# A change to a kernel

A Trainium2 kernel in raw Bass. Each change is traced through the code before it is run; then its result is given, and at the end why.

## The inputs

From the reference program:

~~~python
D_MODEL = 1024
BATCH = 1
SEQ = 1024
DEPTH = 2
HEAD_DIM = 64
A_HEADS = D_MODEL // 4 // HEAD_DIM
A_WIDTH = A_HEADS * HEAD_DIM
B_HEADS = D_MODEL // 2 // (2 * HEAD_DIM)
B_QK = B_HEADS * 2 * HEAD_DIM
B_V = B_HEADS * 2 * HEAD_DIM
C_WIDTH = D_MODEL // 4
MIX_WIDTH = A_WIDTH + B_V + C_WIDTH
IN_COLS = 3 * A_WIDTH + 2 * B_QK + B_V + 3 * C_WIDTH
SPLITS = (A_WIDTH, 2 * A_WIDTH, 3 * A_WIDTH,
          3 * A_WIDTH + B_QK, 3 * A_WIDTH + 2 * B_QK, 3 * A_WIDTH + 2 * B_QK + B_V,
          3 * A_WIDTH + 2 * B_QK + B_V + C_WIDTH, 3 * A_WIDTH + 2 * B_QK + B_V + 2 * C_WIDTH)
DILATED_PATTERNS = ((128, 1), (512, 4), (2048, 16))
Q_BLOCK = 128
CONV_WIDTH = 3
D_FF = ((8 * D_MODEL // 3 + 127) // 128) * 128
ROPE_THETA = 500000.0
ROPE_FRACTION = 4
NORM_EPS = 1e-6
SUBLN_EPS = 1e-5
kernel_name = "hybrid_dilated_diffattn_shortconv_block"
_drawn_inputs = setup_inputs
def setup_inputs(seed: int = 0) -> dict:
    key = jax.random.key(seed)
    ks = jax.random.split(key, 16)
    def nrm(k, shape, scale):
        return jax.random.normal(k, shape, jnp.float32) * scale
    return {
        "x": nrm(ks[0], (BATCH, SEQ, D_MODEL), 1.0),
        "positions": jnp.tile(jnp.arange(SEQ, dtype=jnp.int32)[None, :], (BATCH, 1)),
        "norm_mix_g": 1.0 + nrm(ks[1], (DEPTH, D_MODEL), 0.05),
        "w_in": nrm(ks[2], (DEPTH, D_MODEL, IN_COLS), D_MODEL ** -0.5),
        "lambda_q1": nrm(ks[3], (DEPTH, HEAD_DIM), 0.1),
        "lambda_k1": nrm(ks[4], (DEPTH, HEAD_DIM), 0.1),
        "lambda_q2": nrm(ks[5], (DEPTH, HEAD_DIM), 0.1),
        "lambda_k2": nrm(ks[6], (DEPTH, HEAD_DIM), 0.1),
        "subln_g": 1.0 + nrm(ks[7], (DEPTH, 2 * HEAD_DIM), 0.05),
        "conv_mix_w": nrm(ks[8], (DEPTH, CONV_WIDTH, C_WIDTH), CONV_WIDTH ** -0.5),
        "w_out": nrm(ks[9], (DEPTH, MIX_WIDTH, D_MODEL), MIX_WIDTH ** -0.5),
        "norm_ffn_g": 1.0 + nrm(ks[10], (DEPTH, D_MODEL), 0.05),
        "w_up": nrm(ks[11], (DEPTH, D_MODEL, 2 * D_FF), D_MODEL ** -0.5),
        "conv_ffn_w": nrm(ks[12], (DEPTH, CONV_WIDTH, D_FF), CONV_WIDTH ** -0.5),
        "w_down": nrm(ks[13], (DEPTH, D_FF, D_MODEL), D_FF ** -0.5),
        "final_g": 1.0 + nrm(ks[14], (D_MODEL,), 0.05),
    }
def setup_inputs(seed=0):
    import zlib
    import numpy as np
    out = dict(_drawn_inputs(seed))
    spreads = {}
    factors = {}
    for name, (base, spread) in spreads.items():
        noise = np.random.default_rng([zlib.crc32(name.encode()), seed]).standard_normal(out[name].shape)
        drawn = base * np.exp(spread * noise) if base else spread * noise
        out[name] = __import__('jax').numpy.asarray(drawn.astype(out[name].dtype))
    for name, factor in factors.items():
        out[name] = (out[name] * factor).astype(out[name].dtype)
    return out
~~~

## The kernel

This version passes the check below. Parts that the changes do not touch are left out, as marked.

~~~python
import math
from contextlib import ExitStack
import numpy as np
import concourse.bass as bass
import concourse.mybir as mybir
P = 128
D_MODEL = 1024
SEQ = 1024
DEPTH = 2
HEAD_DIM = 64
A_UNITS = D_MODEL // 4 // P
B_UNITS = D_MODEL // 2 // P
C_UNITS = D_MODEL // 4 // P
D_FF = ((8 * D_MODEL // 3 + 127) // 128) * 128
F_TILES = D_FF // P
KT = D_MODEL // P
QB = SEQ // P
HALF = 512
TAPS = 3
DILATED = ((128, 1), (512, 4), (2048, 16))
ROPE_DIMS = HEAD_DIM // 4
ROPE_THETA = 500000.0
CHUNKS = P // ROPE_DIMS
CHUNK = SEQ // CHUNKS
NORM_EPS, SUBLN_EPS = 1e-6, 1e-5
SCALE = HEAD_DIM ** -0.5
NEG = -1e30
MIX_UNITS = A_UNITS + B_UNITS + C_UNITS
LAYER_TILES = 4 * MIX_UNITS + 3 * F_TILES
TILES = DEPTH * LAYER_TILES
W_SLOTS = 2
DOWN_PAIRS = 3
ROTATE_Q_AT = ((), (0,), (1,), (2,), (3,), (), (), ())
ROTATE_K_AT = ((), (), (), (), (0,), (1,), (2,), (3,))
FILLED = 4
V_CONV_MIX = 0
V_CONV_FFN = V_CONV_MIX + TAPS * C_UNITS
V_NEG_LAM = V_CONV_FFN + TAPS * F_TILES
V_SUBLN_SCALED = V_NEG_LAM + 1
LAY = V_SUBLN_SCALED + 1
V_FFN_G, V_NEXT_G = LAY, LAY + KT
V_SUBLN = V_NEXT_G + KT
V_LAMBDA = V_SUBLN + 1
V_LAM_INIT = V_LAMBDA + 4
V_ONE_LESS = V_LAM_INIT + 1
NV = V_ONE_LESS + 1
TWO_PI = 2 * math.pi
TURN_A = 6.28125
TURN_B = float(np.float32(int((TWO_PI - TURN_A) * 2 ** 20) / 2 ** 20))
TURN_C = TWO_PI - TURN_A - TURN_B
ROUNDER = 1.5 * 2 ** 23
SIN_END = 3.1415925
class Seen:
    def __init__(self):
        self.count = {}
    def __call__(self, semaphore, n=1):
        self.count[semaphore] = self.count.get(semaphore, 0) + n
        return self.count[semaphore]
    def settle(self, engine):
        for semaphore, n in self.count.items():
            if n:
                engine.wait_ge(semaphore, n).then_inc(semaphore, -n)
                self.count[semaphore] = 0
def build(nc, x_t, positions, stream, vectors, first_g, rope, identity, causal, dilation, out_t):
    f32, f32r, bf16, i32 = (mybir.dt.float32, mybir.dt.float32r, mybir.dt.bfloat16, mybir.dt.int32)
    ALU, ACT = mybir.AluOpType, mybir.ActivationFunctionType
    ctx = ExitStack()
    with ctx:
        def sbuf(name, shape, dtype=f32):
            return ctx.enter_context(nc.sbuf_tensor(name, shape, dtype))
        def sem(name):
            return ctx.enter_context(nc.semaphore(name))
        h = sbuf("h", [P, KT, SEQ])
        x_hi = sbuf("x_hi", [P, KT, SEQ], f32r)
        x_lo = sbuf("x_lo", [P, KT, SEQ], f32r)
        stage = sbuf("stage", [P, W_SLOTS, D_MODEL])
        w_hi = sbuf("w_hi", [P, W_SLOTS, D_MODEL], f32r)
        w_lo = sbuf("w_lo", [P, W_SLOTS, D_MODEL], f32r)
        mix_hi = sbuf("mix_hi", [P, SEQ], f32r)
        mix_lo = sbuf("mix_lo", [P, SEQ], f32r)
        q_split = sbuf("q_split", [P, 2, SEQ], f32r)
        k_twice = sbuf("k_twice", [P, 2, SEQ], f32r)
        k_lo = sbuf("k_lo", [P, SEQ], f32r)
        v_cur = sbuf("v_cur", [P, QB, P])
        q_next, k_next = sbuf("q_next", [P, SEQ]), sbuf("k_next", [P, SEQ])
        v_next = sbuf("v_next", [P, SEQ])
        shuffled = v_next
        prob = sbuf("prob", [P, 2, 2, SEQ])
        heads = sbuf("heads", [P, QB, P])
        rstd_all = sbuf("rstd_all", [P, SEQ])
        padded = sbuf("padded", [P, TAPS - 1 + SEQ])
        cos_t, sin_t = sbuf("cos_t", [P, SEQ]), sbuf("sin_t", [P, SEQ])
        eye = sbuf("eye", [P, P])
        causal_mask = sbuf("causal_mask", [P, SEQ], bf16)
        dilated_mask = sbuf("dilated_mask", [P, SEQ])
        vec = sbuf("vec", [P, DEPTH, NV])
        lay = sbuf("lay", [P, LAY])
        neg_top = sbuf("neg_top", [P, 2, 2])
        total_share = sbuf("total_share", [P, 2, 2, 2])
        total, share = total_share[:, 0, :, :], total_share[:, 1, :, :]
        head_sums = sbuf("head_sums", [P, QB])
        factor = sbuf("factor", [P, 1])
        rs = sbuf("rs", [P, 3, QB])
        ps = ctx.enter_context(nc.psum_tensor("ps", [P, 8, HALF], f32))
        ones = heads[:, 2, :]
        gain = heads[:, 3, 0:KT]
        taps = heads[:, 4, 0:2 * TAPS]
        turn_by = heads[:, 5, 0:2]
        lam, lam_exp = heads[:, 6, 0:2 * DEPTH], heads[:, 7, 0:2 * DEPTH]
        squares = (q_next[:, :], k_next[:, :], v_next[:, :], v_cur[:, :, :].rearrange("p b d -> p (b d)"),
                   padded[:, TAPS - 1:], prob[:, 0, 1, :], prob[:, 1, 0, :], prob[:, 1, 1, :])
        diagonal = prob[:, 0, 0, :]
        second = (prob[:, 0, 0, :], prob[:, 0, 1, :], prob[:, 1, 0, :])
        gated = prob[:, 1, 1, :]
        place, angle, turns = (v_cur[:, n, :] for n in range(3))
        sine, cosine = heads[:, 0, :], heads[:, 1, :]
        def bank(b, n=1):
            return ps[:, b:b + n, :].rearrange("p b t -> p (b t)")
        PROJ, SCORE, TURNED, HEAD = 0, 2, 6, 7
        DOWN = SCORE
        turned_groups = (padded[:, TAPS - 1:TAPS - 1 + HALF], padded[:, TAPS - 1 + HALF:])
        def turned_bank(i, n):
            return PROJ + 1 if i >= QB // 2 and n % 2 else TURNED
        SPARE = SCORE + 2
        stage_full = [sem(f"stage_full{s}") for s in range(W_SLOTS)]
        stage_free = sem("stage_free")
        w_ready, w_free = sem("w_ready"), sem("w_free")
        pool_seq = sem("pool_seq")
        vectors_in, gain_in = sem("vectors_in"), sem("gain_in")
        eye_in, masks_in = sem("eye_in"), sem("masks_in")
# ... lines 131 to 133 left out
        dve_seq, act_seq = sem("dve_seq"), sem("act_seq")
        x_lo_ready = sem("x_lo_ready")
        half_done, half_free = sem("half_done"), sem("half_free")
        down_done, down_free = sem("down_done"), sem("down_free")
        mix_ready = sem("mix_ready")
# ... lines 139 to 154 left out
        turned_done, turned_out = sem("turned_done"), sem("turned_out")
# ... lines 156 to 185 left out
            def split(s):
                pool.wait_ge(stage_full[s], seen(stage_full[s], 16))
                pool.wait_ge(w_free, seen(w_free))
                pool.tensor_copy(w_hi[:, s, :], stage[:, s, :]).then_inc(pool_seq, 1)
                pool.wait_ge(pool_seq, seen(pool_seq))
                pool.tensor_tensor(w_lo[:, s, :], stage[:, s, :], w_hi[:, s, :].bitcast(f32), ALU.subtract)\
                    .then_inc(pool_seq, 1)
                pool.wait_ge(pool_seq, seen(pool_seq))
                pool.sem_inc(w_ready, 1)
                pool.sem_inc(stage_free, 1)
            def add_squares(m, other):
                pool.tensor_tensor(squares[m], squares[m], squares[other], ALU.add).then_inc(pool_seq, 1)
                pool.wait_ge(pool_seq, seen(pool_seq))
            def start_sums():
                for m in (0, 2, 4):
                    pool.wait_ge(squares_ready, seen(squares_ready, 2))
                    add_squares(m, m + 1)
            def end_sums():
                pool.wait_ge(squares_ready, seen(squares_ready, 2))
                add_squares(6, 7)
                add_squares(0, 2)
                pool.sem_inc(pairs_ready, 1)
            def sublayer(tiles, last=False):
                start_sums()
                split(1)
                end_sums()
                seen.settle(pool)
                with pool.Fori(0, (tiles - 2) // W_SLOTS):
                    for s in range(W_SLOTS):
                        split(s)
                    seen.settle(pool)
                if not last:
                    split(0)
# ... lines 219 to 230 left out
        def _(pe):
            seen = Seen()
            slot = [0]
            def next_slot():
                s = slot[0]
                slot[0] = (s + 1) % W_SLOTS
                return s
            def three_pass(out, slices, moving, start, stop):
                (s, w), (hi, lo) = slices, moving
                first = pe.matmul(out, w_hi[:, s, w], hi, start=start, stop=False)
                pe.matmul(out, w_hi[:, s, w], lo, start=False, stop=False)
                return first, pe.matmul(out, w_lo[:, s, w], hi, start=False, stop=stop)
            def project_half(s, n):
                t = slice(n * HALF, (n + 1) * HALF)
                if n == 0:
                    pe.wait_ge(w_ready, seen(w_ready))
                pe.wait_ge(half_free, seen(half_free))
                for k in range(KT):
                    begun, last = three_pass(bank(PROJ + n), (s, slice(k * P, (k + 1) * P)),
                                             (x_hi[:, k, t], x_lo[:, k, t]), k == 0, k == KT - 1)
                    if n == 0 and k == 0:
                        begun.then_inc(w_free, 1)
                last.then_inc(half_done, 1)
            def project():
                s = next_slot()
                for n in range(2):
                    project_half(s, n)
            def down(last=False):
                pairs = 2 if last else DOWN_PAIRS
                s = next_slot()
                pe.wait_ge(w_ready, seen(w_ready))
                pe.wait_ge(mix_ready, seen(mix_ready))
                if last:
                    pe.wait_ge(down_free, seen(down_free))
                for m in range(KT):
                    pe.wait_ge(down_free, seen(down_free))
                    for n in range(2):
                        t = slice(n * HALF, (n + 1) * HALF)
                        begun, ended = three_pass(bank(DOWN + 2 * (m % pairs) + n), (s, slice(m * P, (m + 1) * P)),
                                                  (mix_hi[:, t], mix_lo[:, t]), True, True)
                        if m == 0 and n == 0:
                            begun.then_inc(w_free, 1)
                    ended.then_inc(down_done, 1)
                if last:
                    pe.sem_inc(down_free, 1)
            def sum_squares():
                pe.wait_ge(partial_ready, seen(partial_ready))
                for b in range(QB):
                    last = pe.matmul(ps[:, HEAD, b:b + 1], squares[0][:, b * P:(b + 1) * P], ones[:, 0:1],
                                     start=True, stop=True)
                last.then_inc(sum_done, 1)
            def spread():
                pe.wait_ge(diag_ready, seen(diag_ready))
                for n in range(2):
                    last = pe.matmul(bank(SCORE + n), ones[:, :], diagonal[:, n * HALF:(n + 1) * HALF],
                                     start=True, stop=True)
                last.then_inc(spread_done, 1)
            def start_normed():
                slots = (next_slot(), next_slot())
                banks = (PROJ, SPARE)
                pe.wait_ge(half_free, seen(half_free, 2))
                for s, first_bank in zip(slots, banks):
                    pe.wait_ge(w_ready, seen(w_ready))
                    for k in range(KT):
                        w = slice(k * P, (k + 1) * P)
                        if s == slots[0]:
                            pe.wait_ge(x_hi_ready, seen(x_hi_ready))
                        for n in range(2):
                            t = slice(n * HALF, (n + 1) * HALF)
                            begun = pe.matmul(bank(first_bank + n), w_hi[:, s, w], x_hi[:, k, t],
                                              start=k == 0, stop=False)
                            if s == slots[0] and k == 0 and n == 0:
                                begun.then_inc(w_free, 1)
                            pe.matmul(bank(first_bank + n), w_lo[:, s, w], x_hi[:, k, t], start=False, stop=False)
                sum_squares()
                for s, first_bank in zip(slots, banks):
                    for k in range(KT):
                        w = slice(k * P, (k + 1) * P)
                        if s == slots[0]:
                            pe.wait_ge(x_lo_ready, seen(x_lo_ready))
                        for n in range(2):
                            last = pe.matmul(bank(first_bank + n), w_hi[:, s, w], x_lo[:, k, n * HALF:(n + 1) * HALF],
                                             start=False, stop=k == KT - 1)
                            if k == KT - 1:
                                last.then_inc(half_done, 1)
                            elif s == slots[1] and k == 0 and n == 0:
                                last.then_inc(w_free, 1)
                spread()
            def scores(i, j):
                if i == 0 and j == 1:
                    pe.wait_ge(cur_ready, seen(cur_ready))
                pe.wait_ge(score_free, seen(score_free))
                keys = (i + 1) * P
                rows, queries = slice(HEAD_DIM * j, HEAD_DIM * (j + 1)), slice(i * P, (i + 1) * P)
                for n in range(0, keys, HALF):
                    wide = min(HALF, keys - n)
                    out = ps[:, SCORE + 2 * j + n // HALF, 0:wide]
                    pe.matmul(out, q_split[:, j, queries], k_twice[:, j, n:n + wide], start=True, stop=False)
                    last = pe.matmul(out, q_split[rows, j, queries], k_lo[rows, n:n + wide], start=False, stop=True)
                last.then_inc(score_done, 1)
            def turn(source, blocks, to):
                for b in range(blocks):
                    last = pe.transpose(ps[:, to, b * P:(b + 1) * P], source[:, b * P:(b + 1) * P], eye[:, :])
                last.then_inc(turned_done, 1)
            def groups(i, dilated):
                return [(j, b, min(4, i + 1 - b)) for j in ((1, 0) if dilated else (0,)) for b in range(0, i + 1, 4)]
            def turn_group(i, dilated, n):
                j, b, blocks = groups(i, dilated)[n]
                if n == 0 or j != groups(i, dilated)[n - 1][0]:
                    pe.wait_ge(prob_ready, seen(prob_ready))
                turn(prob[:, i % 2, j, b * P:], blocks, turned_bank(i, n))
            def ahead(i):
                return 2 if i >= QB // 2 else 1
            def start_attend(i, dilated):
                for n in range(ahead(i)):
                    turn_group(i, dilated, n)
            def end_attend(i, dilated):
                todo = groups(i, dilated)
                pe.wait_ge(head_free, seen(head_free))
                for n, (j, b0, blocks) in enumerate(todo):
                    pe.wait_ge(turned_out, seen(turned_out))
                    if n + ahead(i) < len(todo) and ahead(i) == 1:
                        turn_group(i, dilated, n + 1)
                    for b in range(b0, b0 + blocks):
                        last = pe.matmul(ps[:, HEAD, j * P:(j + 1) * P], turned_groups[n % 2][:, (b - b0) * P:(b - b0 + 1) * P],
                                         v_cur[:, b, :], start=b == 0, stop=b == i)
                    if n + ahead(i) < len(todo) and ahead(i) == 2:
                        turn_group(i, dilated, n + 2)
                last.then_inc(head_done, 1)
            def turn_v():
                pe.wait_ge(v_ready, seen(v_ready))
                for b in range(QB):
                    last = pe.transpose(ps[:, TURNED + b // 4, (b % 4) * P:(b % 4 + 1) * P],
                                        v_next[:, b * P:(b + 1) * P], eye[:, :])
                last.then_inc(v_turned, 1)
            def turn_heads():
                pe.wait_ge(heads_ready, seen(heads_ready))
                for b in range(QB):
                    last = pe.transpose(ps[:, SCORE + b // 4, (b % 4) * P:(b % 4 + 1) * P], heads[:, b, :], eye[:, :])
                last.then_inc(heads_turned, 1)
            def unit(dilated):
                for i in range(QB):
                    if i < FILLED:
                        s = s if i % 2 else next_slot()
                        project_half(s, i % 2)
                    if i == 0:
                        turn_v()
                    scores(i, 1)
                    if i:
                        start_attend(i - 1, dilated)
                    scores(i, 0)
                    if i == 1:
                        pe.wait_ge(v_kept, seen(v_kept))
                    if i:
                        end_attend(i - 1, dilated)
                start_attend(QB - 1, dilated)
                end_attend(QB - 1, dilated)
                s = next_slot()
                project_half(s, 0)
                turn_heads()
                project_half(s, 1)
                down()
            pe.wait_ge(lam_ready, seen(lam_ready))
            pe.matmul(ps[:, TURNED, 0:2 * DEPTH], ones[:, :], lam[:, :], start=True, stop=True).then_inc(lam_summed, 1)
            pe.wait_ge(eye_in, 16)
            seen.settle(pe)
            with pe.Fori(0, DEPTH):
                start_normed()
                project()
                seen.settle(pe)
                with pe.Fori(0, A_UNITS):
                    unit(True)
                    seen.settle(pe)
                with pe.Fori(0, B_UNITS - 1):
                    unit(False)
                    seen.settle(pe)
                unit(False)
                for _ in range(3):
                    project()
                down()
                down(last=True)
                start_normed()
                project()
                project()
                down()
                seen.settle(pe)
                with pe.Fori(0, (F_TILES - 2) // 2):
                    for _ in range(2):
                        project()
                        project()
                        down()
                    seen.settle(pe)
                down(last=True)
                seen.settle(pe)
            sum_squares()
            spread()
        @block.scalar
        def _(act):
            seen = Seen()
            def square_tile(m, loaded):
                if loaded:
                    act.wait_ge(x_in[m], 16)
                else:
                    act.wait_ge(h_new, seen(h_new))
                act.activation(squares[m], h[:, m, :], ACT.Square).then_inc(squares_ready, 1)
            def head_tile(m):
                act.activation(x_hi[:, m, :], h[:, m, :], ACT.Copy, scale=gain[:, m:m + 1]).then_inc(act_seq, 1)
                act.wait_ge(act_seq, seen(act_seq))
                act.sem_inc(x_hi_ready, 1)
                act.sem_inc(x_hi_kept, 1)
            def prepare(loaded=False):
                for m in range(KT):
                    square_tile(m, loaded)
                    if KT // 2 <= m < KT - 1:
                        head_tile(m - KT // 2)
                for m in range(KT // 2 - 1, KT):
                    head_tile(m)
            def keep_rstd():
                act.wait_ge(spread_done, seen(spread_done))
                act.activation(rstd_all[:, :], bank(SCORE, 2), ACT.Copy).then_inc(rstd_ready, 1)
            def keep_turned(i, n, size):
                act.wait_ge(turned_done, seen(turned_done))
                act.activation(turned_groups[n % 2][:, 0:size], ps[:, turned_bank(i, n), 0:size], ACT.Copy)\
                   .then_inc(turned_out, 1)
            def keep_v():
                act.wait_ge(v_turned, seen(v_turned))
                act.activation(v_cur[:, :, :].rearrange("p b d -> p (b d)"), bank(TURNED, 2), ACT.Copy)\
                   .then_inc(v_kept, 1)
            def keep_next():
                low, high = slice(0, HEAD_DIM), slice(HEAD_DIM, P)
                for new, copies in ((q_next, ((low, q_split[low, 0, :]), (high, q_split[high, 1, :]))),
                                    (k_next, ((low, k_twice[low, 0, :]), (low, k_twice[high, 0, :]),
                                              (high, k_twice[low, 1, :]), (high, k_twice[high, 1, :])))):
                    act.wait_ge(next_ready, seen(next_ready))
                    for rows, out in copies:
                        act.activation(out, new[rows, :], ACT.Copy).then_inc(act_seq, 1)
                    act.wait_ge(act_seq, seen(act_seq, len(copies)))
                    act.sem_inc(next_kept, 1)
            def keep_head(i, dilated):
                act.wait_ge(head_done, seen(head_done))
                act.wait_ge(share_ready, seen(share_ready))
                if dilated:
                    for j in range(2):
                        dims = slice(HEAD_DIM * j, HEAD_DIM * (j + 1))
                        own = slice(j * P + dims.start, j * P + dims.stop)
                        act.activation(heads[:, i, dims], ps[:, HEAD, own], ACT.Copy, scale=share[:, i % 2, j:j + 1])\
                           .then_inc(act_seq, 1)
                        act.wait_ge(act_seq, seen(act_seq))
                else:
                    act.activation(heads[:, i, :], ps[:, HEAD, 0:P], ACT.Copy, scale=share[:, i % 2, 0:1])\
                       .then_inc(act_seq, 1)
# ... lines 482 to 486 left out
            def exps(i, j, dilated):
                scores = prob[:, i % 2, j, 0:(i + 1) * P]
                act.wait_ge(top_ready, seen(top_ready))
                act.activation(scores, scores, ACT.Exp, bias=neg_top[:, i % 2, j:j + 1], scale=-1.0,
                               accum_out=total[:, i % 2, j:j + 1]).then_inc(act_seq, 1)
                act.wait_ge(act_seq, seen(act_seq))
                if dilated:
                    act.sem_inc(prob_ready, 1)
                act.sem_inc(exp_done, 1)
            def keep_hi(source):
                act.wait_ge(value_ready, seen(value_ready))
                act.activation(mix_hi[:, :], source, ACT.Copy).then_inc(hi_ready, 1)
            def unit(dilated, next_attends=True):
                keep_v()
                exps(0, 1, dilated)
                exps(0, 0, dilated)
                for i in range(QB):
                    sizes = [min(4, i + 1 - b) for _ in range(2 if dilated else 1) for b in range(0, i + 1, 4)]
                    for n in range(max(2, len(sizes))):
                        if n < len(sizes):
                            keep_turned(i, n, sizes[n] * P)
                        if n < 2 and i + 1 < QB:
                            exps(i + 1, 1 - n, dilated)
                    act.wait_ge(turned_done, seen.count[turned_done]).then_inc(prob_free, 1)
                    keep_head(i, dilated)
                act.sem_inc(heads_ready if dilated else head_sums_ready, 1)
                if next_attends:
                    keep_next()
                act.wait_ge(heads_turned, seen(heads_turned))
                head_gain = 1.0 if dilated else lay[:, V_SUBLN_SCALED:V_SUBLN_SCALED + 1]
                act.activation(mix_hi[:, :], bank(SCORE, 2), ACT.Copy, scale=head_gain).then_inc(hi_ready, 1)
            def conv_center(out, tap):
                act.wait_ge(gate_ready, seen(gate_ready))
                act.activation(out, padded[:, TAPS - 1:], ACT.Copy, scale=tap).then_inc(gate_used, 1)
            def hidden(f):
                conv_center(k_next[:, :], taps[:, TAPS * (f % 2) + 2:TAPS * (f % 2) + 3])
                act.wait_ge(conv_ready, seen(conv_ready))
                act.activation(k_next[:, :], k_next[:, :], ACT.Silu).then_inc(silu_done, 1)
                keep_hi(k_next[:, :])
# ... lines 526 to 574 left out
        def _(dve):
            seen = Seen()
            def evacuate(n, out, first_bank=PROJ):
                t = slice(n * HALF, (n + 1) * HALF)
                dve.wait_ge(half_done, seen(half_done))
                dve.tensor_tensor(out[:, t], bank(first_bank + n), rstd_all[:, t], ALU.mult).then_inc(dve_seq, 1)
                dve.wait_ge(dve_seq, seen(dve_seq))
                if first_bank == PROJ:
                    dve.sem_inc(half_free, 1)
            def absorb():
                for m in range(KT):
                    dve.wait_ge(x_hi_kept, seen(x_hi_kept))
                    dve.scalar_tensor_tensor(x_lo[:, m, :], h[:, m, :], gain[:, m:m + 1], x_hi[:, m, :].bitcast(f32),
                                             ALU.mult, ALU.subtract).then_inc(dve_seq, 1)
                    dve.wait_ge(dve_seq, seen(dve_seq))
                    dve.sem_inc(x_lo_ready, 1)
            def add_down(m, pairs=DOWN_PAIRS):
                dve.wait_ge(down_done, seen(down_done))
                dve.tensor_tensor(h[:, m, :], bank(DOWN + 2 * (m % pairs), 2), h[:, m, :], ALU.add)\
                   .then_inc(dve_seq, 1)
                dve.wait_ge(dve_seq, seen(dve_seq))
                dve.sem_inc(down_free, 1)
            def add_last_down(layer, g):
                dve.tensor_copy(gain[:, :], vec[:, bass.ds(layer, 1), g:g + KT].rearrange("p o v -> p (o v)"))\
                   .then_inc(dve_seq, 1)
                dve.wait_ge(dve_seq, seen(dve_seq))
                for m in range(KT):
                    add_down(m, 2)
                    dve.sem_inc(h_new, 1)
# ... lines 604 to 606 left out
                dve.wait_ge(dve_seq, seen(dve_seq))
                dve.tensor_scalar(y.bitcast(i32), mean.bitcast(i32), 1, None, ALU.arith_shift_right)\
                   .then_inc(dve_seq, 1)
                dve.wait_ge(dve_seq, seen(dve_seq))
                dve.tensor_scalar(y.bitcast(i32), y.bitcast(i32), -1.0, float(0x5F3759DF), ALU.mult, ALU.add)\
                   .then_inc(dve_seq, 1)
                dve.wait_ge(dve_seq, seen(dve_seq))
                for _ in range(3):
                    dve.scalar_tensor_tensor(t, y, -0.5, y, ALU.mult, ALU.mult).then_inc(dve_seq, 1)
                    dve.wait_ge(dve_seq, seen(dve_seq))
                    dve.tensor_tensor(t, t, mean, ALU.mult).then_inc(dve_seq, 1)
                    dve.wait_ge(dve_seq, seen(dve_seq))
                    dve.scalar_tensor_tensor(y, t, 1.5, y, ALU.add, ALU.mult).then_inc(dve_seq, 1)
                    dve.wait_ge(dve_seq, seen(dve_seq))
                return y
            def start_norm():
                dve.memset(ones[:, :], 1.0).then_inc(dve_seq, 1)
                dve.wait_ge(dve_seq, seen(dve_seq))
                dve.wait_ge(pairs_ready, seen(pairs_ready))
                for m, other in ((4, 6), (0, 4)):
                    dve.tensor_tensor(squares[m], squares[m], squares[other], ALU.add).then_inc(dve_seq, 1)
                    dve.wait_ge(dve_seq, seen(dve_seq))
                dve.sem_inc(partial_ready, 1)
                dve.wait_ge(sum_done, seen(sum_done))
                y = rsqrt(ps[:, HEAD, 0:QB], D_MODEL, NORM_EPS)
                blocks = [P, QB, P]
                dve.tensor_tensor(diagonal.rearrange("p (b q) -> p b q", q=P),
                                  eye[:, :].unsqueeze(1).broadcast_to(blocks), y.unsqueeze(2).broadcast_to(blocks),
                                  ALU.mult).then_inc(dve_seq, 1)
                dve.wait_ge(dve_seq, seen(dve_seq))
                dve.sem_inc(diag_ready, 1)
                dve.wait_ge(rstd_ready, seen(rstd_ready))
            def rotate(x, steps=range(4)):
                swap = [p ^ (ROPE_DIMS // 2) for p in range(32)]
                for step in steps:
                    if step == 0:
                        dve.stream_shuffle(shuffled[:, :], x[:, :], swap).then_inc(dve_seq, 1)
                    elif step == 1:
                        dve.tensor_tensor(shuffled[:, :], shuffled[:, :], sin_t[:, :], ALU.mult).then_inc(dve_seq, 1)
                    elif step == 2:
                        dve.tensor_tensor(x[:, :], x[:, :], cos_t[:, :], ALU.mult).then_inc(dve_seq, 1)
                    else:
                        dve.tensor_tensor(x[:, :], x[:, :], shuffled[:, :], ALU.add).then_inc(dve_seq, 1)
                    dve.wait_ge(dve_seq, seen(dve_seq))
                    if step == 3:
                        dve.sem_inc(next_ready, 1)
            def split_next():
                low, high = slice(0, HEAD_DIM), slice(HEAD_DIM, P)
                for new, rests in ((q_next, ((low, q_split[low, 0, :], q_split[high, 0, :]),
                                             (high, q_split[high, 1, :], q_split[low, 1, :]))),
                                   (k_next, ((low, k_twice[low, 0, :], k_lo[low, :]),
                                             (high, k_twice[high, 1, :], k_lo[high, :])))):
                    dve.wait_ge(next_kept, seen(next_kept))
                    for rows, head, rest in rests:
                        dve.tensor_tensor(rest, new[rows, :], head.bitcast(f32), ALU.subtract).then_inc(dve_seq, 1)
                    dve.wait_ge(dve_seq, seen(dve_seq, len(rests)))
                dve.sem_inc(cur_ready, 1)
            def tops(i, dilated):
                keys, at = (i + 1) * P, i % 2
                mask = dilated_mask if dilated else causal_mask
                if i >= 2:
                    dve.wait_ge(prob_free, seen(prob_free))
                for j in (1, 0):
                    dve.wait_ge(score_done, seen(score_done))
                    dve.tensor_tensor_reduce(out=prob[:, at, j, 0:keys], in0=bank(SCORE + 2 * j, 2)[:, 0:keys],
                                             in1=mask[:, SEQ - keys:SEQ], scale=-SCALE,
                                             scalar=3e38, op0=ALU.add, op1=ALU.min,
                                             accum_out=neg_top[:, at, j:j + 1]).then_inc(dve_seq, 1)
                    dve.wait_ge(dve_seq, seen(dve_seq))
                    dve.sem_inc(top_ready, 1)
                    if i < QB - 1:
                        dve.sem_inc(score_free, 1)
            def invert(i):
                dve.wait_ge(exp_done, seen(exp_done, 2))
                dve.reciprocal(share[:, i % 2, :], total[:, i % 2, :]).then_inc(dve_seq, 1)
                dve.wait_ge(dve_seq, seen(dve_seq))
                dve.sem_inc(share_ready, 1)
            def subtract(i):
                keys, at = (i + 1) * P, i % 2
                p0, p1 = prob[:, at, 0, 0:keys], prob[:, at, 1, 0:keys]
                dve.scalar_tensor_tensor(factor[:, :], share[:, at, 1:2], lay[:, V_NEG_LAM:V_NEG_LAM + 1],
                                         total[:, at, 0:1], ALU.mult, ALU.mult).then_inc(dve_seq, 1)
                dve.wait_ge(dve_seq, seen(dve_seq))
                dve.scalar_tensor_tensor(p0, p1, factor[:, :], p0, ALU.mult, ALU.add).then_inc(dve_seq, 1)
                dve.wait_ge(dve_seq, seen(dve_seq))
                dve.sem_inc(prob_ready, 1)
            def keep_lo(source, gain=1.0):
                dve.wait_ge(hi_ready, seen(hi_ready))
                dve.scalar_tensor_tensor(mix_lo[:, :], source, gain, mix_hi[:, :].bitcast(f32),
                                         ALU.mult, ALU.subtract).then_inc(dve_seq, 1)
                dve.wait_ge(dve_seq, seen(dve_seq))
                dve.sem_inc(mix_ready, 1)
            def unit(dilated, next_attends=True):
                halves = [(x, n) for x in (q_next, k_next) for n in range(2)]
                for i in range(QB):
                    if i < FILLED:
                        x, n = halves[i]
                        evacuate(n, x)
                    tops(i, dilated)
                    if next_attends:
                        rotate(q_next, ROTATE_Q_AT[i])
                        rotate(k_next, ROTATE_K_AT[i])
                    invert(i)
                    if not dilated:
                        subtract(i)
                dve.wait_ge(prob_free, seen(prob_free, 2))
                if not dilated:
                    dve.wait_ge(head_sums_ready, seen(head_sums_ready))
                    y = rsqrt(head_sums[:, :], P, SUBLN_EPS)
                    for b in range(QB):
                        dve.tensor_scalar(heads[:, b, :], heads[:, b, :], y[:, b:b + 1], None, ALU.mult)\
                           .then_inc(dve_seq, 1)
                    dve.wait_ge(dve_seq, seen(dve_seq, QB))
                    dve.sem_inc(heads_ready, 1)
                if next_attends:
                    split_next()
                evacuate(0, v_next)
                if dilated:
                    keep_lo(bank(SCORE, 2))
                else:
                    keep_lo(bank(SCORE, 2), lay[:, V_SUBLN_SCALED:V_SUBLN_SCALED + 1])
                evacuate(1, v_next)
                for m in range(KT):
                    add_down(m)
                if next_attends:
                    dve.sem_inc(v_ready, 1)
                    dve.sem_inc(score_free, 2)
            def conv_taps(out, tap):
                dve.wait_ge(gate_used, seen(gate_used))
                for back in (1, 2):
                    dve.scalar_tensor_tensor(out[:, :], padded[:, TAPS - 1 - back:TAPS - 1 - back + SEQ],
                                             tap(TAPS - 1 - back), out[:, :], ALU.mult, ALU.add).then_inc(dve_seq, 1)
                    dve.wait_ge(dve_seq, seen(dve_seq))
            def hidden(f, down=True, up_bank=PROJ):
                for n in range(2):
                    evacuate(n, padded[:, TAPS - 1:])
                dve.sem_inc(gate_ready, 1)
                conv_taps(k_next, lambda j: taps[:, TAPS * (f % 2) + j:TAPS * (f % 2) + j + 1])
                dve.sem_inc(conv_ready, 1)
                for n in range(2):
                    evacuate(n, q_next, up_bank)
                if down:
                    for m in range(KT):
                        add_down(m)
                dve.wait_ge(silu_done, seen(silu_done))
                dve.tensor_tensor(k_next[:, :], k_next[:, :], q_next[:, :], ALU.mult).then_inc(dve_seq, 1)
                dve.wait_ge(dve_seq, seen(dve_seq))
                dve.sem_inc(value_ready, 1)
                keep_lo(k_next[:, :])
            dve.memset(ones[:, :], 1.0).then_inc(dve_seq, 1)
            dve.wait_ge(dve_seq, seen(dve_seq))
            dve.memset(padded[:, 0:TAPS - 1], 0.0).then_inc(dve_seq, 1)
            dve.wait_ge(dve_seq, seen(dve_seq))
            dve.memset(sin_t[:, :], 0.0).then_inc(dve_seq, 1)
            dve.wait_ge(dve_seq, seen(dve_seq))
            dve.memset(cos_t[:, :], 1.0).then_inc(dve_seq, 1)
            dve.wait_ge(dve_seq, seen(dve_seq))
            dve.sem_inc(tables_free, 1)
            dve.sem_inc(half_free, 2)
            dve.sem_inc(down_free, DOWN_PAIRS)
            dve.sem_inc(w_free, 1)
            dve.wait_ge(vectors_in, 16)
            for layer in range(DEPTH):
                for n in range(2):
                    c = V_LAMBDA + 2 * n
                    dve.tensor_tensor(lam[:, 2 * layer + n:2 * layer + n + 1], vec[:, layer, c:c + 1],
                                      vec[:, layer, c + 1:c + 2], ALU.mult).then_inc(dve_seq, 1)
                    dve.wait_ge(dve_seq, seen(dve_seq))
            dve.sem_inc(lam_ready, 1)
            dve.wait_ge(pos_in, 32)
            dve.tensor_copy(angle, place.bitcast(i32)).then_inc(dve_seq, 1)
            dve.wait_ge(dve_seq, seen(dve_seq))
            dve.tensor_scalar(angle, angle, turn_by[:, 0:1], None, ALU.mult).then_inc(dve_seq, 1)
            dve.wait_ge(dve_seq, seen(dve_seq))
            dve.tensor_scalar(turns, angle, 1 / TWO_PI, None, ALU.mult).then_inc(dve_seq, 1)
            dve.wait_ge(dve_seq, seen(dve_seq))
            dve.tensor_scalar(turns, turns, ROUNDER, None, ALU.add).then_inc(dve_seq, 1)
            dve.wait_ge(dve_seq, seen(dve_seq))
            dve.tensor_scalar(turns, turns, -ROUNDER, None, ALU.add).then_inc(dve_seq, 1)
            dve.wait_ge(dve_seq, seen(dve_seq))
            for part in (TURN_A, TURN_B, TURN_C):
                dve.scalar_tensor_tensor(angle, turns, -part, angle, ALU.mult, ALU.add).then_inc(dve_seq, 1)
                dve.wait_ge(dve_seq, seen(dve_seq))
            dve.tensor_scalar(angle, angle, -SIN_END, SIN_END, ALU.max, ALU.min).then_inc(dve_seq, 1)
            dve.wait_ge(dve_seq, seen(dve_seq))
            dve.tensor_scalar(turns, angle, -1.0, None, ALU.mult).then_inc(dve_seq, 1)
            dve.wait_ge(dve_seq, seen(dve_seq))
            dve.tensor_tensor(place, turns, angle, ALU.min).then_inc(dve_seq, 1)
            dve.wait_ge(dve_seq, seen(dve_seq))
            dve.tensor_scalar(place, place, math.pi / 2, None, ALU.add).then_inc(dve_seq, 1)
            dve.wait_ge(dve_seq, seen(dve_seq))
            dve.tensor_scalar(turns, angle, turn_by[:, 1:2], None, ALU.mult).then_inc(dve_seq, 1)
            dve.wait_ge(dve_seq, seen(dve_seq))
            dve.sem_inc(angle_ready, 1)
            dve.wait_ge(lam_exped, seen(lam_exped))
            for layer in range(DEPTH):
                c = slice(V_NEG_LAM, V_NEG_LAM + 1)
                dve.tensor_tensor(vec[:, layer, c], lam_exp[:, 2 * layer + 1:2 * layer + 2],
                                  lam_exp[:, 2 * layer:2 * layer + 1], ALU.subtract).then_inc(dve_seq, 1)
                dve.wait_ge(dve_seq, seen(dve_seq))
                dve.tensor_tensor(vec[:, layer, c], vec[:, layer, c],
# ... lines 808 to 814 left out
            with dve.Fori(0, DEPTH) as layer:
# ... lines 816 to 821 left out
                for out, first_bank in ((q_next, PROJ), (k_next, SPARE)):
                    for n in range(2):
                        evacuate(n, out, first_bank)
                dve.sem_inc(score_free, 2)
                dve.wait_ge(tables_in, 16 * 4)
# ... lines 827 to 830 left out
                for n in range(2):
                    evacuate(n, v_next)
                dve.sem_inc(v_ready, 1)
                seen.settle(dve)
# ... lines 835 to 841 left out
                def gate(c, x):
                    dve.tensor_tensor(padded[:, TAPS - 1:], c, x, ALU.mult).then_inc(dve_seq, 1)
                    dve.wait_ge(dve_seq, seen(dve_seq))
                    dve.sem_inc(gate_ready, 1)
                def convolve(u, b, c):
                    conv_taps(c, lambda j: lay[:, V_CONV_MIX + TAPS * u + j:V_CONV_MIX + TAPS * u + j + 1])
                    dve.tensor_tensor(gated, b, c, ALU.mult).then_inc(dve_seq, 1)
                    dve.wait_ge(dve_seq, seen(dve_seq))
                gate(k_next[:, :], v_next[:, :])
                evacuate(0, second[0])
                convolve(0, q_next[:, :], k_next[:, :])
                dve.sem_inc(value_ready, 1)
                evacuate(1, second[0])
                keep_lo(gated)
                for out in second[1:]:
                    for n in range(2):
                        evacuate(n, out)
                gate(second[1], second[2])
                convolve(1, second[0], second[1])
# ... lines 861 to 867 left out
                def load_taps(at, n):
                    dve.tensor_copy(taps[:, 0:TAPS * n], lay[:, bass.ds(at, TAPS * n)]).then_inc(dve_seq, 1)
                    dve.wait_ge(dve_seq, seen(dve_seq))
# ... lines 871 to 887 left out
def by_feature(a):
    return np.reshape(a, (-1, P)).T
def weight_stream(w_in, w_out, w_up, w_down):
    def projection(w, c):
        return w[:, c:c + P].reshape(KT, P, P).transpose(1, 0, 2).reshape(P, KT * P)
# ... lines 893 to 911 left out
def masks_by_distance():
    d = np.arange(P)[:, None] + SEQ - P - np.arange(SEQ)[None, :]
    held = sum(((d >= 0) & (d % step == 0) & (d <= window)).astype(np.float64) for window, step in DILATED)
    causal = np.where(d >= 0, 0.0, NEG)
    dilation = np.where(held > 0, np.log(np.maximum(held, 1)) / SCALE, NEG)
    return causal, dilation.astype(np.float32)
def kernel(x, positions, norm_mix_g, w_in, lambda_q1, lambda_k1, lambda_q2, lambda_k2, subln_g, conv_mix_w,
# ... lines 919 to 927 left out
    for layer in range(DEPTH):
        v = vectors[:, layer]
        v[:, V_FFN_G:V_FFN_G + KT] = by_feature(norm_ffn_g[layer])
        v[:, V_NEXT_G:V_NEXT_G + KT] = by_feature(norm_mix_g[layer + 1] if layer + 1 < DEPTH else final_g)
        for j in range(TAPS):
            v[:, V_CONV_MIX + j:V_CONV_FFN:TAPS] = by_feature(conv_mix_w[layer, j])
# ... lines 934 to 938 left out
        v[:, V_LAM_INIT], v[:, V_ONE_LESS] = lam_init, 1.0 - lam_init
    half = ROPE_DIMS // 2
    freq = (np.float32(ROPE_THETA) ** (-(np.arange(half, dtype=np.float32) * np.float32(2.0) / ROPE_DIMS)))
    rope = np.stack([np.tile(freq, 2), np.repeat([-1.0, 1.0], half)], axis=1).astype(np.float32)
    chunks = np.reshape(positions, (1, CHUNKS, CHUNK))
# ... lines 944 to 956 left out
    ins = [nc.dram_tensor(n, a.shape, mybir.dt.from_np(a.dtype), kind="ExternalInput").ap() for n, a in arrays.items()]
    out = nc.dram_tensor("out_t", (D_MODEL, SEQ), mybir.dt.float32, kind="ExternalOutput").ap()
# ... lines 959 to 962 left out
~~~

## The check

Each version is built for the chip and then run in the instruction-level simulator with its race detector on. The run must end, and the outputs must be finite and agree with the reference within bounds. A version can fail by a data race, a semaphore race, a deadlock, NaN or inf, wrong values, a read of memory that it has not written, or a refusal by the build. The simulator fills memory that was never written with NaN and refuses most reads of bytes that still belong to an earlier tile.

## Change 1, to the kernel above

~~~diff
--- before.py
+++ after.py
@@ -30,9 +30,9 @@
 TILES = DEPTH * LAYER_TILES
 W_SLOTS = 2
 DOWN_PAIRS = 3
-ROTATE_Q_AT = ((), (0,), (1,), (2,), (3,), (), (), ())
-ROTATE_K_AT = ((), (), (), (), (0,), (1,), (2,), (3,))
-FILLED = 4
+ROTATE_Q_AT = ((), (), (0, 1), (2,), (3,), (), (), ())
+ROTATE_K_AT = ((), (), (), (), (), (0,), (1, 2), (3,))
+FILLED_AT = (0, 1, 3, 4)
 V_CONV_MIX = 0
 V_CONV_FFN = V_CONV_MIX + TAPS * C_UNITS
 V_NEG_LAM = V_CONV_FFN + TAPS * F_TILES
@@ -370,18 +370,20 @@
                 last.then_inc(heads_turned, 1)
             def unit(dilated):
                 for i in range(QB):
-                    if i < FILLED:
-                        s = s if i % 2 else next_slot()
-                        project_half(s, i % 2)
                     if i == 0:
+                        s = next_slot()
+                        project_half(s, 0)
                         turn_v()
                     scores(i, 1)
-                    if i:
-                        start_attend(i - 1, dilated)
                     scores(i, 0)
+                    if i and i in FILLED_AT:
+                        half = FILLED_AT.index(i)
+                        s = s if half % 2 else next_slot()
+                        project_half(s, half % 2)
                     if i == 1:
                         pe.wait_ge(v_kept, seen(v_kept))
                     if i:
+                        start_attend(i - 1, dilated)
                         end_attend(i - 1, dilated)
                 start_attend(QB - 1, dilated)
                 end_attend(QB - 1, dilated)
@@ -699,16 +701,19 @@
             def unit(dilated, next_attends=True):
                 halves = [(x, n) for x in (q_next, k_next) for n in range(2)]
                 for i in range(QB):
-                    if i < FILLED:
-                        x, n = halves[i]
-                        evacuate(n, x)
                     tops(i, dilated)
                     if next_attends:
                         rotate(q_next, ROTATE_Q_AT[i])
                         rotate(k_next, ROTATE_K_AT[i])
+                    if i in FILLED_AT:
+                        x, n = halves[FILLED_AT.index(i)]
+                        if i >= QB // 2:
+                            evacuate(n, x)
                     invert(i)
                     if not dilated:
                         subtract(i)
+                    if i in FILLED_AT and i < QB // 2:
+                        evacuate(n, x)
                 dve.wait_ge(prob_free, seen(prob_free, 2))
                 if not dilated:
                     dve.wait_ge(head_sums_ready, seen(head_sums_ready))
~~~

### Trace

1. The diff, hunk by hunk.
   - Constants: `ROTATE_Q_AT` becomes steps 0 and 1 at i=2, 2 at i=3, 3 at i=4. `ROTATE_K_AT` becomes 0 at i=5, 1 and 2 at i=6, 3 at i=7. `FILLED = 4` becomes `FILLED_AT = (0, 1, 3, 4)`. Buffers: q_next, k_next, shuffled (= v_next).
   - PE `unit`: half 0 is projected at i=0, half 1 at i=1, half 2 at i=3 and half 3 at i=4. The last three come after `scores(i, 0)`. `start_attend(i - 1)` moves behind both scores, the projection and the v_kept wait. Banks 0 and 1 (PROJ), 2 to 5 (SCORE), 6 (TURNED); semaphores half_free, half_done, w_ready, w_free, prob_ready.
   - DVE `unit`: the evacuations move from before `tops` to the end of the trip for i=0, 1, 3, and to between `rotate` and `invert` for i=4. Semaphores half_done, half_free, share_ready, prob_ready.

2. Slots and half numbers. `half = FILLED_AT.index(i)` gives 1, 2, 3 at i=1, 3, 4, and `half % 2` gives 1, 0, 1. `next_slot()` runs at i=0 and at half 2, so a unit still takes two slots here, then one for v and one for `down`. `s` is bound at i=0. The w_ready wait in `project_half` stands under `n == 0` and runs twice. The weight order is unchanged. Closed.

3. Does half_free let the PE overwrite an unread PROJ bank in `project_half`? Two credits stand at unit entry: each earlier half projected into PROJ has been evacuated, and the first two came from `dve.sem_inc(half_free, 2)`. Halves 0 and 1 use them. Half 2 (bank 0) needs the third increment, which is the evacuation of half 0 at the end of DVE trip 0. Half 3 (bank 1) needs the fourth, the evacuation of half 1 at the end of trip 1. Both are the right evacuations. Closed by `pe.wait_ge(half_free, seen(half_free))`.

4. Rotations. q_next is complete after DVE trip 1; step 0 reads it at i=2. k_next is complete after the i=4 evacuation; its step 0 is at i=5. The shared buffer `shuffled` is last read for q by step 3 at i=4 and first rewritten for k at i=5. Each step ends with `dve.wait_ge(dve_seq, seen(dve_seq))`. The first write of shuffled, at i=2, overwrites v_next, which `turn_v` reads on PE before `scores(0, 1)`. `tops` has waited for score_done by then, and the Trainium skill's TensorE page says matmuls complete in program order. Four steps of each are still made, so next_ready still gets two increments. Closed.

5. Can the new order deadlock? DVE trip 0: `tops(0)` needs scores(0). `invert(0)` needs exps(0), which need only tops and `keep_v`. Evacuating half 0 needs the projection PE made before `turn_v`. Trip 1 evacuates half 1, which PE projects after `scores(1, 0)`; that score needs score_free 4 = 2 + 2 from tops(0). Trip 3 evacuates half 2, projected after scores(3), whose last credit is from tops(2).
   Trip 4 evacuates half 3 before `invert(4)`. PE reaches that projection after attend(2) in trip 3 and scores(4); these need nothing later than prob_ready for block 2, tops(3) and the ACT work on block 2 or earlier, in dilated units exps(3, 1) too. `invert(4)` is not among them. No cycle shows.

6. Bank 6. `turn_v` writes banks 6 and 7, and `keep_v` reads them. At i=1 PE waits for v_kept and only then starts attend(0), so the move tightens this order. Closed.

7. Bank 1 has a second user: `return PROJ + 1 if i >= QB // 2 and n % 2 else TURNED`. For i=4, group n=1 is transposed into bank 1. In the version before, half 3 was evacuated in trip 3 ahead of `tops(3)`, so any later top_ready covered it. Now it is evacuated in trip 4, after tops(4). What holds back the bank-1 transpose of attend(4)?
   PE trip 5 runs scores(5, 1), scores(5, 0), then `start_attend(4, dilated)` with `ahead(4)` = 2, hence turn_group(4, 0) and turn_group(4, 1) with no turned_out wait between.

8. The undilated case. `groups(4, False)` is [(0, 0, 4), (0, 4, 1)]. Group 0 waits for prob_ready, the fifth increment, from `subtract(4)` on DVE. `subtract(4)` comes after `evacuate(1, k_next)`, which itself ends with a dve_seq wait. The read of bank 1 is therefore finished. Closed for B units.

9. The dilated case. `groups(4, True)` is [(1, 0, 4), (1, 4, 1), (0, 0, 4), (0, 4, 1)]. Group 0 waits for prob_ready; two waits a block make this count 9. The ninth increment is from ACT in exps(4, 1), since `if dilated: act.sem_inc(prob_ready, 1)` runs in the order (0,1), (0,0), (1,1) and so on. exps(4, 1) waits for top_ready 9, which DVE gives after the j=1 reduce of tops(4). Group 1 has the same j as group 0, so it waits for nothing and writes bank 1.
   DVE after that ninth top_ready still has to do: the j=0 reduce, rotate step 3 on q_next, and `evacuate(1, k_next)`, which reads bank 1.

10. Does another wait on PE cover the evacuation?
    - score_free: scores(5, 1) needs 11 = 2 + 9 and scores(5, 0) needs 12 = 2 + 10. Both are met by the two increments of tops(4), before the evacuation.
    - half_free: the last wait was for half 3's own projection, count 4. The fifth increment, made by the evacuation in question, is waited for only at `project_half(s, 0)` after attend(7).
    - head_free and turned_out: the last waits were in end_attend(3). ACT's side of those is about block 3 or earlier. keep_head is partly left out, but the printed `act.wait_ge(share_ready, seen(share_ready))` for block 3 or earlier stands behind invert(3) at most, before trip 4's evacuation. The head_free wait of block 4 is in `end_attend(4)`, after both transposes.
    - ACT in block 3: keep_turned(3, 0), exps(4, 1), keep_turned(3, 1), exps(4, 0). Nothing here waits for `invert(4)`.
    So no chain leads from the DVE read of bank 1 to the PE write of bank 1. The placing before `invert(4)` protects through `subtract` only, which dilated units do not run.

11. Consequence. The projection left half 3 in columns 0 to 511 of bank 1 and DVE reads all of it; the transpose of block 4 writes columns 0 to 127 on all partitions. The bytes overlap. The PSUM page of the Trainium skill also says that a TensorE write and a VectorE read of one bank and quadrant at once is an error, whatever the columns. In practice the DVE may well be done first, because attend(3) lies between on PE, but timing is not an order. The first A unit of the first layer meets this.

12. Remaining places. In the last B unit (`next_attends=False`) the rotations are skipped while all four halves are still evacuated, `x, n` being bound outside that condition; q_next and k_next are complete before `gate(k_next[:, :], v_next[:, :])`. Blocks 5 to 7 use bank 1 with no projection outstanding until after attend(7). No further fault appears.

13. Weighing. Counts, slots, rotations and progress hold. One fault remains: in dilated units the evacuation of half 3 from bank PROJ + 1 is unordered with the transpose of group 1 of block 4 into the same bank. The missing order exists on every schedule, and the forecast is that the race detector reports it in the first dilated unit, before any value is compared.

Verdict before the run: it fails with a data race (chance of passing: 7 in 100).

### Result

The version failed with a data race.

~~~text
PsumBankConflict: PSUM bank conflict (core 0): PE WRITE(ps) and the earlier DVE READ(ps) both use PSUM bank 1, partitions 0-31, and nothing orders them: the earlier instruction is DVE instruction #102 and engine PE is only synchronized with DVE instructions through #100.
Prior Instruction I-3995 : DVE TensorTensor wait:S[half_done]>=4 out=[dt.float32@k_next_set+512:[[1024, 128], [1, 512]]] in=[dt.float32@ps_set+512:[[4096, 128], [1, 512]], dt.float32@rstd_all_set+512:[[1024, 128], [1, 512]]] op=AluOpType.mult  update:S[dve_seq]++1
Current Instruction I-793 :  PE Matmult out=[dt.float32@ps_set+512:[[4096, 128], [1, 128]]] in=[dt.float32@eye_set:[[128, 128], [1, 128]], dt.float32@prob_set+1536:[[4096, 128], [1, 128]]] start_tensor_calc=True stop_tensor_calc=True is_transpose=True tile_size=(128, 128) tile_position=(0, 0)  update:S[turned_done]++1
~~~

## Trying a fix

Steps 9 to 11 found it: DVE #102, I-3995, is `evacuate(1, k_next)` reading bank 1 (`half_done` 4). PE I-793 is block 4's group 1 transpose, which is ordered only through DVE #100. PE must wait for that evacuation's `half_free` before `start_attend(4, True)`.

~~~diff
--- before.py
+++ after.py
@@ -384,4 +384,6 @@
                         pe.wait_ge(v_kept, seen(v_kept))
                     if i:
+                        if i == QB // 2 + 1:
+                            pe.wait_ge(half_free, seen.count[half_free] + 2)
                         start_attend(i - 1, dilated)
                         end_attend(i - 1, dilated)
~~~

Two credits stand at entry, so the four evacuations make `half_free` increments three to six. PE has counted four; waiting for count plus two reaches the sixth, half 3's, without consuming credits. Step 10 calls it the fifth, which is half 2's. That evacuation needs only PE work up to trip 4, so no cycle appears. The next increment follows a projection after this wait. B units wait redundantly. A hidden second fault is the remaining risk. Chance of passing: 91 in 100.

The patched version passed the check.

The passing run bears out the missing order, and the patch cures the fault; the patched version was not run on a chip. "PE must wait" is too strong: evacuating half 3 before `tops(4)` would also order it. The wait stands before group 0, which writes bank 6, so that transpose's overlap with the evacuation is given up. Change 1 otherwise remains, and the printed code shows no other fault.

## Why change 1 failed

The rule is on the Trainium skill's PSUM page: a TensorE write and a VectorE read of one bank and quadrant at once is an error. A chip is exposed whenever they overlap in time, and columns 0 to 127 share bytes too.

In the original kernel half 3 was evacuated in trip 3 before `tops(3)`, so later `top_ready` signals covered it.

The trace in hindsight. The forecast was right. Steps 9 and 10 decided it: the DVE signals that the dilated `prob_ready` wait and both `score_free` waits need come before the evacuation.

Step 10 miscounts in "The fifth increment, made by the evacuation in question, is waited for only at `project_half(s, 0)`". The evacuation of half 3 makes the sixth, which the failing version first required at `project_half(s, 1)`. The missing order stands.

Step 10 leaned on `keep_head`, partly left out, but only on its printed `share_ready` wait. The result leaves step 11's view of timing open. Step 8's cover by `subtract(4)` agrees with the code; an undilated unit alone was not run.

To carry over. When an evacuation of a PSUM bank moves, find every access to that bank by another engine that must follow it, including ones whose bank is chosen by a function such as `turned_bank`, and check in each unit variant that a semaphore signalled after the evacuation reaches that access, directly or through a chain of waits.
